# A change to a kernel

A Trainium2 kernel in raw Bass. Each change is traced through the code before it is run; then its result is given, and at the end why.

## The inputs

From the reference program:

~~~python
D_MODEL = 2048
BATCH = 1
SEQ = 256
DEPTH = 2
HEAD_DIM = 128
EPS = 1e-6
DN_QK_HEADS = 8
DN_V_HEADS = 16
DN_DK = 128
DN_DV = 128
DN_CONV = 4
DN_CHUNK = 64
SW_HEADS = 8
SW_PATTERNS = ((128, 1), (512, 4), (2048, 16))
SW_GROUPS = 3
SW_BLOCK = 128
ROPE_THETA = 500000.0
ROPE_DIM = HEAD_DIM // 4
SC_WIDTH = 3072
SC_CONV = 3
A_Q = DN_QK_HEADS * DN_DK
A_K = DN_QK_HEADS * DN_DK
A_V = DN_V_HEADS * DN_DV
A_Z = A_V
B_Q = SW_GROUPS * SW_HEADS * HEAD_DIM
B_K = SW_HEADS * HEAD_DIM
B_V = SW_HEADS * HEAD_DIM
B_Z = B_V
HYB_IN = A_Q + A_K + A_V + A_Z + 2 * DN_V_HEADS + B_Q + B_K + B_V + B_Z
HYB_MIX = A_V + B_V
N_EVEN = (DEPTH + 1) // 2
N_ODD = DEPTH // 2
DEPTH_2 = 1
SSM_WIDTH = D_MODEL // 2
SSM_GROUP = 16
SSM_GROUPS = SSM_WIDTH // SSM_GROUP
SSM_STATE = 64
DT_MIN = 0.001
DT_MAX = 0.1
ATTN_HEADS = 8
ATTN_WIDTH = ATTN_HEADS * HEAD_DIM
MOBA_BLOCK = 256
MOBA_TOPK = 3
Q_BLOCK = 128
REL_BUCKETS = 32
REL_MAX_DIST = 128
D_FF = 4 * D_MODEL
N_MOD = 6
NEG_INF = -1e30
def setup_inputs(seed=0):
    out = dict(first_inputs(seed))
    for name, value in second_inputs(seed + 1).items():
        if name != "x":
            out[name + "_2"] = value
    return out
def setup_inputs(seed=0):
    import zlib
    import numpy as np
    out = dict(_drawn_inputs(seed))
    spreads = {}
    factors = {'rel_bias_2': 3.609,
     'norm_mix_g_2': 8.0,
     'ssm_a_re_2': 64.0,
     'ssm_a_im_2': 64.0,
     'ssm_log_dt_2': 64.0,
     'ssm_b_re_2': 64.0,
     'ssm_b_im_2': 64.0,
     'ssm_c_re_2': 64.0,
     'ssm_c_im_2': 64.0,
     'w_glu_2': 2.712,
     'b_glu_2': 61.92,
     'norm_mlp_g_2': 6.132,
     'norm_final_g_2': 7.811}
    for name, (base, spread) in spreads.items():
        noise = np.random.default_rng([zlib.crc32(name.encode()), seed]).standard_normal(out[name].shape)
        drawn = base * np.exp(spread * noise) if base else spread * noise
        out[name] = __import__('jax').numpy.asarray(drawn.astype(out[name].dtype))
    for name, factor in factors.items():
        out[name] = (out[name] * factor).astype(out[name].dtype)
    return out
~~~

## The kernel

This version passes the check below. Parts that the changes do not touch are left out, as marked.

~~~python
import math
import numpy as np
import concourse.bass as bass
from concourse import mybir
P = 128
T = 256
D = 2048
KC = D // P
EPS = 1e-6
NEG = -1e30
F32 = mybir.dt.float32
F32R = mybir.dt.float32r
# ... lines 13 to 18 left out
PATTERNS = 3
SC_CHUNKS = 3072 // P
SSM_GROUPS = 64
SSM_P = 16
SSM_CHUNKS = SSM_GROUPS * SSM_P // P
# ... lines 24 to 29 stand in the diff
RING = 4
AHEAD = 3
POOL_ALL = (0, 1, 2, 3)
POOL_NONE = ()
POOL_REST = (1, 3)
# ... lines 35 to 42 left out
VEC_WIDTHS = [
    ("norm0", 16), ("norm1", 16), ("final1", 16), ("mix", 16), ("mlp", 16), ("final2", 16),
# ... lines 45 to 73 left out
def program(nc, stack, ins, out_d):
# ... lines 75 to 91 left out
    tmp = place("tmp", [P, 4, T])
# ... lines 93 to 110 left out
    def V(name, a=0, n=None):
        at, w = VEC[name]
        n = w - a if n is None else n
        if isinstance(a, int):
            return vec[:, at + a:at + a + n]
        return vec[:, bass.ds(at + a, n)]
# ... lines 117 to 120 left out
    sq0 = nc.alloc_sbuf_tensor_at("sq0", [P, KC, T], F32, offset=hid_at)
# ... lines 122 to 142 left out
    Em = place("Em", [P, 4, P])
# ... lines 144 to 260 left out
    side = stack.enter_context(nc.psum_tensor("side", [P, 2048], F32))
    ps0, ps1, ps2, ps3 = [side[:, 512 * n:512 * n + 512] for n in range(4)]
# ... lines 263 to 280 left out
    norm_sq, norm_acc, norm_sum, norm_var, norm_rn, norm_bc = (
# ... lines 282 to 291 left out
    def S(name):
        name = COUNTS_ON.get(name, name)
        if name not in Z:
            Z[name] = sem(name)
        return Z[name]
# ... lines 297 to 347 left out
    ATT_SLOT = [2 * (RING * q) for q, _ in ATT_GROUPS]
# ... lines 349 to 362 left out
    SQ_AT = {n: 7 * n for n in range(5)}
# ... lines 364 to 371 left out
    def four(ap):
        return ap.unsqueeze(1).to_broadcast([P, 4, ap.shape[1]])
    block = stack.enter_context(nc.Block())
    @block.sync
    def _(sp):
        for n in range(4):
            sp.dma_start(x[:, 4 * n:4 * n + 4, :], ins["x"][:, 4 * n:4 * n + 4, :]).then_inc(loads[f"x{n}"], 16)
        def slab(q, slot):
            if not (isinstance(q, int) and q == 0):
                wait_lo(sp, q - 1, slot)
            sp.dma_start(raw[:, slot, :], ins["stream"][4 * q + slot]).then_inc(raw_in[slot], 16)
        sp.dma_start(cst[:], ins["cst"]).then_inc(loads["first"], 16)
        slab(0, 0)
        sp.dma_start(vec[:], ins["vec"]).then_inc(loads["first"], 16)
        for slot in range(1, RING):
            slab(0, slot)
        sp.dma_start(hyc[:], ins["hyc"]).then_inc(loads["hyb"], 16)
        sp.dma_start(wab_at[:], ins["wab"]).then_inc(loads["hyb"], 16)
        with sp.Fori(1, Q_SC) as q:
            for slot in range(RING):
                slab(q, slot)
        def ada(t0, m, ring):
            sp.wait_ge(S("ada_used"), t0 + m + 1)
            t = (t0 + m) % ADA_RING if isinstance(t0, int) else m % ADA_RING
            sp.dma_start(ring[t][:, :], ins["ada"][t0 + m]).then_inc(ada_in[t], 16)
# ... lines 397 to 401 left out
        with sp.Fori(0, N_SC_ITER) as j:
            quads(Q_SC + 8 * j, 8, 20 * j, loads_at(ADA_SC))
        sp.wait_ge(S("cond"), 1)
        sp.dma_start(cond_dram, cond[:, :]).then_inc(loads["cond_out"], 16)
        for i in range(4):
            quads(Q_SCOUT + 3 * i, 3, T_SCOUT + 6 * i, loads_at(ADA_SCOUT))
        with sp.Fori(Q_U, Q_WO) as q:
            quads(q, 1, 0, {})
        for i in range(4):
            if i == 1:
                sp.wait_ge(S("mrg_lo"), 4)
                sp.wait_ge(loads["cond_out"], 16)
                sp.dma_start(cond[:, :], cond_dram).then_inc(loads["cond"], 16)
            quads(Q_WO + 2 * i, 2, T_WO, loads_at(ADA_WO, -8 * i), late_ada)
        with sp.Fori(Q_FF, Q_FF + 16) as q:
            quads(q, 1, 0, {})
        with sp.Fori(0, 8) as i:
            quads(Q_FF + 16 + 4 * i, 4, T_FF + 4 * i, loads_at(ADA_FF), late_ada)
        with sp.Fori(Q_FF + 48, Q_END + 1) as q:
# ... lines 421 to 428 stand in the diff
    def _(pe):
        mm = nc.tensor.matmul
        def group(g, q0, nslabs, rhs, ready, hook=None, slot0=0):
            for sl in range(nslabs):
                q, slot = q0 + sl // RING, sl % RING
# ... lines 434 to 436 left out
                for n in range(SLAB_N):
                    if sl == 0:
                        wait(pe, bank_freed, 4 * g + n - 3)
                    for k in range(SLAB_K):
                        at = (k * SLAB_N + n) * P
                        mm(G[n][:, :], wh[:, slot, at:at + P], rhs(sl * SLAB_K + k), start=sl == 0 and k == 0,
                           stop=False, skip_group_check=True)
                    for k in range(SLAB_K):
                        at = (k * SLAB_N + n) * P
                        last = sl == nslabs - 1 and k == SLAB_K - 1
                        op = mm(G[n][:, T:2 * T], wl[:, slot, at:at + P], rhs(sl * SLAB_K + k)[:, 0:T], start=False,
                                stop=last, skip_group_check=True)
# ... lines 449 to 460 left out
        def sums(n, src, j, first, last):
            for which, t in enumerate(src):
                for c in range(2):
                    op = mm(ps0[:, 2 * which + c:2 * which + c + 1], t[:, j, c * P:(c + 1) * P], ones[:, 0:1],
                            start=first and which == 0 and c == 0, stop=last, skip_group_check=True)
            return op
        def earlier(n):
            acc = (norm_bufs[n][0],) + ((yv,) if n == 2 else ())
            pe.wait_ge(S("acc_one"), n)
            sums(n, acc, 0, True, False)
        def busy(count):
            for _ in range(count):
# ... lines 473 to 487 stand in the diff
                at = c + 2 if n == 2 else c
                op = nc.tensor.transpose(ps1[:, c * P:(c + 1) * P], rn[:, at:at + 1].to_broadcast([P, P]), ident)
            op.then_inc(norm_bc, 1)
            if n == 2:
                for c in range(2):
# ... lines 493 to 505 stand in the diff
                op.then_inc(S("gate_pe"), 1)
            elif step == 1:
                pe.wait_ge(S("gate_dve"), 2)
                for c in range(2):
                    o = ps1[:, 32 * c:32 * c + 32]
                    mm(o, gsum[0:64, c * P:(c + 1) * P], H("sel")[0:64, :], start=True, stop=False,
                       skip_group_check=True)
                    op = mm(o, gsum[0:32, T + c * P:T + (c + 1) * P], H("sel")[0:32, :], start=False, stop=True,
                            skip_group_check=True)
                op.then_inc(S("gate_pe"), 1)
            elif step == 2:
                pe.wait_ge(S("gate_dve"), 5)
                for c in range(2):
                    mm(ps0[:, 16 * c:16 * c + 16], upper, gnat[:, :, c], start=True, stop=True)
                    op = mm(ps0[:, 32 + 16 * c:48 + 16 * c], ones, gnat[:, :, c], start=True, stop=True)
                op.then_inc(S("gate_pe"), 1)
        def delta(s, it):
            if s == 0:
                pe.wait_ge(S("d_sq"), it + 1)
                for a in range(2):
                    for c in range(2):
                        op = mm(ps0[:, 2 * a + c:2 * a + c + 1], sqq[:, a, c * P:(c + 1) * P], ones[:, 0:1],
                                start=True, stop=True)
                op.then_inc(S("p_norm"), 1)
            elif s == 1:
                pe.wait_ge(S("l_rn"), it + 1)
                for j in range(4):
                    nc.tensor.transpose(ps0[:, j * P:(j + 1) * P], rn[:, j:j + 1].to_broadcast([P, P]), ident)
                for j in range(4):
                    op = nc.tensor.transpose(ps1[:, j * P:(j + 1) * P], gsel[:, j:j + 1].to_broadcast([P, P]), ident)
                op.then_inc(S("p_bc"), 1)
            elif s == 2:
                pe.wait_ge(S("d_qk"), it + 1)
                for c in range(2):
                    qk_ = ps2[:, :].rearrange("p (a c i) -> p a c i", a=2, c=2)[:, :, c, :]
                    op = mm(qk_, qkv[:, 1, c * P:(c + 1) * P], qkv[:, 0:2, c * P:(c + 1) * P], start=True, stop=True)
                op.then_inc(S("p_kk"), 1)
            elif s == 3:
# ... lines 544 to 548 left out
                for j in range(4):
                    op = nc.tensor.transpose(ps1[:, j * P:(j + 1) * P],
                                             qkv[:, 2 + j // 2, (j % 2) * P:(j % 2 + 1) * P], ident)
                op.then_inc(S("p_nat"), 1)
            elif s == 10:
                pe.wait_ge(S("a_nat"), it + 1)
                pe.wait_ge(S("base_moved"), 96 * it + 128)
                for j in range(4):
                    op = mm(ps0[:, j * P:(j + 1) * P], gB[:, j, :], Em[:, j, :], start=True, stop=True)
                op.then_inc(S("p_N"), 1)
            elif s == 11:
                pe.wait_ge(S("d_N"), 2 * it + 1)
                for j in range(4):
                    left = Dm[:, j, :].rearrange("p (m two b) -> p m two b", two=2, b=BASE)[:, :, 0, :]
                    op = mm(ps0[:, j * 64:(j + 1) * 64], NT[:, j, :], left, start=True, stop=True)
                op.then_inc(S("p_W"), 1)
            elif s == 12:
                pe.wait_ge(S("d_W"), 4 * it + 1)
                for j in range(4):
                    op = nc.tensor.transpose(ps1[:, j * P:(j + 1) * P], Dm[:, j, :], ident)
                op.then_inc(S("p_E"), 1)
            elif s == 13:
                pe.wait_ge(S("a_E"), it + 1)
                for j in range(4):
                    op = mm(ps0[:, j * P:(j + 1) * P], gB[:, j, :], Em[:, j, :], start=True, stop=True)
                op.then_inc(S("p_N"), 1)
            elif s == 14:
                pe.wait_ge(S("d_N"), 2 * it + 2)
                for j in range(4):
                    op = mm(ps1[:, j * P:(j + 1) * P], NT[:, j, :], Dm[:, j, :], start=True, stop=True)
                op.then_inc(S("p_W"), 1)
            elif s == 15:
                pe.wait_ge(S("d_W"), 4 * it + 2)
                for j in range(4):
                    op = mm(ps0[:, j * P:(j + 1) * P], NT[:, j, :], Wm[:, j, :], start=True, stop=True)
                op.then_inc(S("p_W"), 1)
            elif s == 16:
                pe.wait_ge(S("d_W"), 4 * it + 3)
                for j in range(4):
                    op = mm(ps1[:, j * P:(j + 1) * P], Wm[:, j, :], NT[:, j, :], start=True, stop=True)
                op.then_inc(S("p_W"), 1)
            elif s == 17:
                pe.wait_ge(S("d_W"), 4 * it + 4)
                for v in range(2):
                    mm(ps2[:, v * P:(v + 1) * P], Em[:, 2 * v, :], rhsv[:, 2 * v, :], start=True, stop=True)
                    op = mm(ps2[:, (2 + v) * P:(3 + v) * P], kb[:, 2 * v + 1, :], Em[:, 2 * v + 1, :],
                            start=True, stop=True)
                op.then_inc(S("p_v0"), 1)
            elif s == 18:
                pe.wait_ge(S("a_v0"), it + 1)
                for v in range(2):
                    op = mm(ps0[:, v * P:(v + 1) * P], kd[:, v, :], vn0[:, v, :], start=True, stop=True)
                op.then_inc(S("p_S"), 1)
            elif s == 19:
                pe.wait_ge(S("d_S"), it + 1)
                for v in range(2):
                    o = ps0[:, (2 + v) * P:(3 + v) * P]
                    mm(o, Em[:, 2 * v + 1, :], rhsv[:, 2 * v + 1, :], start=True, stop=False)
                    op = mm(o, wTn[:, v, :], Sst[:, v, :], start=False, stop=True)
                op.then_inc(S("p_v1"), 1)
            elif s == 20:
                pe.wait_ge(S("d_v1"), it + 1)
                for v in range(2):
                    mm(ps1[:, 2 * v * P:(2 * v + 1) * P], vn0[:, v, :], gA[:, 2 * v, :], start=True, stop=True)
                    o = ps1[:, (2 * v + 1) * P:(2 * v + 2) * P]
                    mm(o, Sst[:, v, :], qe[:, v, :], start=True, stop=False)
                    op = mm(o, vn1[:, v, :], gA[:, 2 * v + 1, :], start=False, stop=True)
                op.then_inc(S("p_o"), 1)
            elif s == 21:
                pe.wait_ge(S("a_o"), it + 1)
                for j in range(4):
                    op = mm(ps2[:, j:j + 1], sqo[:, j, :], ones[:, 0:1], start=True, stop=True)
                op.then_inc(S("p_osum"), 1)
            elif s == 22:
                pe.wait_ge(S("l_orn"), it + 1)
                for j in range(4):
                    op = nc.tensor.transpose(ps2[:, j * P:(j + 1) * P], rn[:, 4 + j:5 + j].to_broadcast([P, P]), ident)
                op.then_inc(S("p_obc"), 1)
        def attn(k, it):
            if k == 1:
                pe.wait_ge(bank_freed, 12 * it + 12)
                for c in range(2):
                    op = nc.tensor.transpose(ps3[:, c * P:(c + 1) * P], bb[:, 4, c * P:(c + 1) * P], ident)
                op.then_inc(S("bp_vn"), 1)
            elif k == 2:
                pe.wait_ge(S("b_vn"), it + 1)
                pe.wait_ge(S("b_rope"), it + 1)
                for a in range(PATTERNS):
                    op = mm(ps3[:, a * P:(a + 1) * P], bb[:, a, 0:P], bb[:, 3, 0:P], start=True, stop=True)
                op.then_inc(S("bp_s"), 1)
            elif k == 3:
                pe.wait_ge(S("b_s"), 3 * it + 1)
                for a in range(2):
                    op = mm(ps3[:, a * T:(a + 1) * T], bb[:, a, P:T], bb[:, 3, :], start=True, stop=True)
                op.then_inc(S("bp_s"), 1)
            elif k == 4:
                pe.wait_ge(S("b_s"), 3 * it + 2)
                mm(ps3[:, 0:T], bb[:, 2, P:T], bb[:, 3, :], start=True, stop=True).then_inc(S("bp_s"), 1)
            elif k == 6:
                pe.wait_ge(S("b_p"), it + 1)
                for j in range(3):
                    op = nc.tensor.transpose(ps3[:, j * P:(j + 1) * P], Pb[:, j * P:(j + 1) * P], ident)
                op.then_inc(S("bp_pt"), 1)
            elif k == 7:
                pe.wait_ge(S("b_pt"), it + 1)
                mm(ps3[:, 0:T], vnat[:, 0:P], PT[:, 0:T], start=True, stop=False, skip_group_check=True)
                mm(ps3[:, P:T], vnat[:, P:T], PT[:, T:T + P], start=False, stop=True,
                   skip_group_check=True).then_inc(S("bp_o"), 1)
        def heads(it):
            def hook(slot):
                if slot in DELTA_AT:
                    delta(DELTA_AT[slot], it)
# ... lines 661 to 666 stand in the diff
            group(gi, 2 * gi, 8, xs_of, xs_wait(0), lambda slot: gates(GATE_PE.get(slot)), 16 * gi)
        pe.wait_ge(loads["hyb"], 32)
        with pe.Fori(1, QK_HEADS) as h:
            for gi in range(3):
                group(3 * h + gi, 6 * h + 2 * gi, 8, xs_of, lambda sl: None, heads(h - 1), 16 * gi)
# ... lines 672 to 703 left out
        def before_ssm(slot):
            if slot == 8:
                pe.wait_ge(loads["tables"], 32)
                mm(ps0[0:8, :], rel_sb[:, :], L("onehot")[0:32, :], start=True, stop=True).then_inc(S("tp_set"), 1)
            elif 24 <= slot < 28:
# ... lines 709 to 714 left out
                mm((ps1, ps0)[n % 2][:, :], L("flip"), toep[:, 2 * n:2 * n + 2, :], start=True, stop=True
# ... lines 716 to 721 left out
        def readout(two):
# ... lines 723 to 727 left out
            for w in range(2):
                for b in range(2):
                    for e in range(2):
                        q = b + 2 * e
                        op = mm(ps1[32 * q:32 * q + 32, 0:T], cpad[:, w, 64 * q + 32 * par:64 * q + 32 * par + 32],
                                crs[:, b, e, w, :], start=(par == 0 and w == 0), stop=(par == 1 and w == 1),
                                skip_group_check=True)
            op.then_inc(S("mp_y"), 2)
        def ssm(slot):
# ... lines 737 to 740 left out
            if o % 6 == 0:
# ... lines 742 to 745 left out
                for w in range(2):
                    for e in range(2):
                        rows = slice(32 * (i % 2 + 2 * e), 32 * (i % 2 + 2 * e) + 32)
                        op = mm(bu[:, e, w, :], lbt[j % 2][rows, w, i // 2, :], uT[rows, j, :], start=True, stop=True)
# ... lines 750 to 760 left out
        def moba(slot):
# ... lines 762 to 767 left out
            if k == 0:
# ... lines 769 to 772 left out
                mm(ps0[:, P:3 * P], q_[:, P:T], k_, start=True, stop=True).then_inc(S("tp_s"), 1)
# ... lines 774 to 827 left out
    def _(act):
        A = nc.scalar.activation
# ... lines 830 to 837 left out
        def split(q, slot, _):
# ... lines 839 to 841 left out
            A(wh[:, slot, :], raw[:, slot, :], ACT.Copy).then_inc(hi_ready, 1)
        def evac(g, q_end, half=None):
            for n in range(SLAB_N) if half is None else (2 * half, 2 * half + 1):
# ... lines 845 to 849 left out
                A(tmp[:, n, :], G[n][:, T:2 * T], ACT.Copy).then_inc(tmp_ready, 1)
        def squares(n, i):
# ... lines 852 to 856 left out
            for j in range(4):
# ... lines 858 to 866 left out
                if last or j == 3:
                    op.then_inc(norm_sq, 1)
# ... lines 869 to 885 left out
        for q in range(4):
            act.wait_ge(loads[f"x{q}"], 16)
            A(sq0[:, 4 * q:4 * q + 4, :], x[:, 4 * q:4 * q + 4, :], ACT.Square).then_inc(norm_sq, 1 if q < 3 else 4)
# ... lines 889 to 893 left out
        def gates(step):
            if step == 0:
                act.wait_ge(loads["hyb"], 32)
                A(wab2[:, :, 0:32], wab_at[:, :, :], ACT.Copy).then_inc(S("gate_act"), 1)
            elif step == 1:
                act.wait_ge(S("gate_dve"), 3)
                A(gt[:, 1, :], gt[:, 0, :], ACT.Exp, scale=-1.0).then_inc(S("gate_act"), 1)
                A(gt[:, 3, :], gt[:, 2, :], ACT.Exp, scale=-1.0).then_inc(S("gate_act"), 1)
                A(gt[:, 5, :], V("a_log"), ACT.Exp).then_inc(S("gate_act"), 1)
# ... lines 903 to 909 left out
        def conv(slot, h):
            if slot == 30:
                act.wait_ge(S("d_conv"), h + 1)
                A(th[:, :, :], qkv[:, :, :], ACT.Tanh, scale=0.5).then_inc(S("a_tanh"), 1)
# ... lines 914 to 916 left out
        def delta(s, it):
            if s == 0:
                act.wait_ge(bank_freed, 12 * it + 8)
                A(th[:, 2:4, :], zz[:, :, :], ACT.Tanh, scale=0.5).then_inc(S("a_z"), 1)
            elif s == 1:
                act.wait_ge(S("d_gB"), it + 1)
                for j in range(4):
                    v, c = j // 2, j % 2
                    op = A(gB[:, j, :], gB[:, j, :], ACT.Exp, scale=-1.0, bias=gcum[:, 2 * it + v, c:c + 1])
                op.then_inc(S("a_decB"), 1)
                act.wait_ge(S("d_gm"), it + 1)
                A(eg[:, :, :], ps1[:, :].rearrange("p (v c i) -> p v c i", v=2, c=2)[:, :, 1, :],
# ... lines 929 to 933 left out
            elif s == 3:
# ... lines 935 to 937 left out
                for j in range(4):
                    v, c = j // 2, j % 2
                    if c == 1:
                        A(kb[:, j, :], ps0[:, c * P:(c + 1) * P], ACT.Copy, scale=bexp[:, 2 * it + v, c:c + 1])
                    A(rhsv[:, j, :], ps1[:, j * P:(j + 1) * P], ACT.Copy, scale=bhalf[:, 2 * it + v, c:c + 1])
                for v in range(2):
                    op = A(kd[:, v, :], ps0[:, 0:P], ACT.Copy, scale=kdecf[:, 2 * it + v, 0:1])
# ... lines 945 to 952 left out
            elif s == 9:
                act.wait_ge(S("base_moved"), 96 * it + 96)
                act.dma_start(Dm[:, :, :], matrices(D_dram)).then_inc(S("base_moved"), 16)
                act.dma_start(Em[:, :, :], matrices(E_dram)).then_inc(S("base_moved"), 16)
            elif s == 12:
                act.wait_ge(S("p_E"), it + 1)
                A(Em[:, :, :], ps1[:, :], ACT.Copy).then_inc(S("a_E"), 1)
            elif s == 17:
                act.wait_ge(S("p_v0"), it + 1)
                A(vn0[:, :, :], ps2[:, 0:2 * P], ACT.Copy)
                A(wTn[:, :, :], ps2[:, 2 * P:4 * P], ACT.Copy, scale=-1.0).then_inc(S("a_v0"), 1)
            elif s == 20:
                act.wait_ge(S("p_o"), it + 1)
                A(osb[:, :, :], ps1[:, :], ACT.Copy)
                A(sqo[:, :, :], ps1[:, :], ACT.Square).then_inc(S("a_o"), 1)
            elif s == 22:
                act.wait_ge(S("ya"), it + 1)
                A(hid[:, bass.ds(2 * it, 2), 0:T], yh[:, :, :].rearrange("p j i -> p (j i)"), ACT.Copy
                  ).then_inc(S("ya_hi"), 1)
        def attn(k, it):
            if k == 0:
                act.wait_ge(bank_freed, 12 * it + 12)
                A(bth[:, :], bb[:, 5, :], ACT.Tanh, scale=0.5).then_inc(S("ba_z"), 1)
            elif k == 1:
                act.wait_ge(S("bp_vn"), it + 1)
                A(vnat[:, :], ps3[:, 0:T], ACT.Copy).then_inc(S("b_vn"), 1)
# ... lines 979 to 983 left out
            elif k == 6:
                act.wait_ge(S("bp_pt"), it + 1)
                A(PT[:, :], ps3[:, 0:384], ACT.Copy).then_inc(S("b_pt"), 1)
            elif k == 7:
                act.wait_ge(S("yb"), it + 1)
                A(hid[:, 16 + it, 0:T], yb[:, :], ACT.Copy).then_inc(S("yb_hi"), 1)
# ... lines 990 to 996 left out
        def hyb(h, hook=None):
            for gi in range(3):
                walk(6 * h + 2 * gi, 8, split, hook, 16 * gi, POOL_NONE,
                     tail=lambda half: evac(3 * h + gi, 6 * h + 2 * gi + 2, half), tail_at=HEADS_ACT)
# ... lines 1001 to 1007 stand in the diff
            conv(slot, 0)
        def both(h):
            before = heads(h - 1)
            def hook(slot):
# ... lines 1012 to 1019 left out
        for gi in range(4):
            walk(Q_OUTA + 2 * gi, 8, split, heads(7) if gi < 3 else None, 16 * gi, POOL_NONE)
            if gi == 3:
                act.wait_ge(S("first_done"), 1)
                act.dma_start(cond[:, :], ins["cond"].to_broadcast([P, D])).then_inc(loads["cond"], 16)
        for i in range(4):
            walk(Q_OUTB + i, 4, split)
            squares(1, i)
            if i == 0:
                act.wait_ge(loads["cond"], 16)
                A(cond_t[:, :], cond[:, :], ACT.Tanh, scale=0.5).then_inc(S("cond_t"), 1)
        def sc_round(j, hook=None):
# ... lines 1032 to 1035 left out
            A(sth[:, :, :], cc[:, :, :], ACT.Tanh, scale=0.5).then_inc(S("sca_t"), 1)
            act.wait_ge(S("sc_y"), j + 1)
            A(hid[:, 4 * j:4 * j + 4, 0:T] if isinstance(j, int) else hid[:, bass.ds(4 * j, 4), 0:T],
              yv[:, :, :], ACT.Copy).then_inc(S("sc_hi"), 1)
# ... lines 1040 to 1042 left out
        A(trg[:, 0, :], V("log_dt"), ACT.Exp).then_inc(S("s_act"), 1)
# ... lines 1044 to 1058 left out
        def angles(pair):
            act.wait_ge(S("m_cs"), QK_HEADS + pair)
            for e in range(2):
                op = A(ang[:, e, :], L("iota"), ACT.Copy, scale=freq[:, group_of(pair, e):group_of(pair, e) + 1])
            link(op)
            A(turn[:, :, :], ang[:, :, :], ACT.Identity, bias=L("magic")).then_inc(S("m_k"), 1)
        def tables(pair):
            act.wait_ge(S("m_r"), QK_HEADS + pair + 1)
            wait(act, S("m_crs"), QK_HEADS + pair - 1)
            A(CS[:, pair % 2, :, 1, :], turn[:, :, :], ACT.Sin, scale=-TURN)
            link(A(ang[:, :, :], turn[:, :, :], ACT.Abs))
            A(CS[:, pair % 2, :, 0, :], ang[:, :, :], ACT.Sin, scale=-TURN, bias=L("quarter")).then_inc(S("m_cs"), 1)
        def states(j):
            wait(act, S("mp_bt"), QK_HEADS + j)
            A(bs[:, 0, :], bb1[:, j * P:(j + 1) * P], ACT.Copy)
            A(bs[:, 1, :], bb2[:, j * P:(j + 1) * P], ACT.Copy).then_inc(S("m_bs"), 1)
        def outputs(j):
# ... lines 1076 to 1079 left out
            for w in range(2):
                for par in range(2):
                    op = A(cpad[:, w, :].rearrange("p (q s) -> p q s", s=64)[:, :, 48 * par:48 * par + 16],
                           sC[:, w, 8 * j + par:8 * j + 8:2, :], ACT.Copy, scale=L("nsgn") if w == 0 else -1.0)
            op.then_inc(S("m_cp"), 1)
        def gelu(j, k):
            if k == 1:
                act.wait_ge(S("m_y"), QK_HEADS + j + 1)
                link(A(yg[:, :], yt[:, :], ACT.Square))
                A(yg[:, :], yg[:, :], ACT.Identity, scale=0.044715, bias=ones[:, 0:1]).then_inc(S("m_sq"), 1)
            elif k == 3:
                act.wait_ge(S("m_in"), QK_HEADS + j + 1)
                A(yg[:, :], yg[:, :], ACT.Tanh, scale=math.sqrt(2 / math.pi)).then_inc(S("m_t"), 1)
            elif k == 5:
                act.wait_ge(S("m_yg"), QK_HEADS + j + 1)
                A(hid2[:, 16 + j, 0:T], uT[:, j, :], ACT.Copy).then_inc(S("m_hi"), 1)
# ... lines 1096 to 1152 left out
        def glu(i, step):
# ... lines 1154 to 1158 left out
            elif step == 7:
                act.wait_ge(S("glu_y"), i + 1)
                A(hid2[:, 4 * i:4 * i + 4, 0:T], uT[:, 4 * i:4 * i + 4, :], ACT.Copy).then_inc(S("glu_hi"), 1)
# ... lines 1162 to 1169 left out
        def moba(slot):
# ... lines 1171 to 1198 left out
            if k == 1:
# ... lines 1200 to 1203 left out
                A(mvn[:, :], ps1[:, 0:T], ACT.Copy)
# ... lines 1205 to 1208 left out
            elif k == 5:
                act.wait_ge(S("bp_pt"), B_HEADS + h + 1)
                A(mPT[:, :], ps2[:, 0:384], ACT.Copy).then_inc(S("b_pt"), 1)
            elif k == 7:
# ... lines 1213 to 1215 left out
                A(hid2[:, 8 + h, 0:T], ps3[:, 0:T], ACT.Copy).then_inc(S("t_hi"), 1)
        for n, (q, count) in enumerate(ATT_GROUPS):
            walk(Q_ATT + q, count, split, moba, ATT_SLOT[n],
                 tail=lambda half: evac(G_ATT + n, Q_ATT + q + count // RING, half), tail_at=HEADS_ACT)
            if n >= 4:
                act.wait_ge(loads["gate"], 16 * (n - 3))
                A(sgA[:, :, :], sgA[:, :, :], ACT.Tanh, scale=0.5).then_inc(S("p_t"), 1)
        def merge(i):
            def hook(slot):
# ... lines 1225 to 1231 left out
                elif slot == 1:
# ... lines 1233 to 1235 left out
                    A(sgm[i % 2][:, :, :], sgm[i % 2][:, :, :], ACT.Tanh, scale=0.5).then_inc(S("mg_t"), 1)
            return hook
        for i in range(4):
# ... lines 1239 to 1241 left out
            A(hid2[:, 16 + 4 * i:20 + 4 * i, 0:T], smm[i % 2][:, :, :], ACT.Copy, scale=0.5).then_inc(S("mrg_hi"), 1)
# ... lines 1243 to 1245 left out
        def ff_in(c, i, hook=None):
# ... lines 1247 to 1249 left out
            A(hid2[:, 4 * i:4 * i + 4, 0:T] if isinstance(i, int) else hid2[:, bass.ds(4 * i, 4), 0:T],
              mt[:, :, :], ACT.Copy).then_inc(S("ff_hi"), 1)
# ... lines 1252 to 1262 left out
            with act.Fori(0, 4) as i:
                ff_out(c, i)
        with act.Fori(0, 4) as i:
            ff_in(FF_QUARTERS - 1, i)
# ... lines 1267 to 1272 stand in the diff
            if slot not in mine:
                return
            pool.wait_ge(hi_ready, 4 * q + slot + 1)
            if not (isinstance(q, int) and q == 0):
# ... lines 1277 to 1283 left out
        def heads(it):
            def hook(slot):
# ... lines 1286 to 1291 left out
                if ATTN_AT.get(slot) == 0:
                    qk = bb[0:32, 0:4, :]
                    cosb, sinb = (H(n)[0:32, :].unsqueeze(1).to_broadcast([32, 4, T]) for n in ("cos", "sin"))
                    pool.wait_ge(S("b_half"), it + 1)
                    nc.gpsimd.tensor_tensor(rb[:, :, :], rb[:, :, :], sinb, ALU.mult)
                    nc.gpsimd.tensor_tensor(qk, qk, cosb, ALU.mult).then_inc(S("b_cos"), 1)
                    pool.wait_ge(S("b_cos"), it + 1)
                    nc.gpsimd.tensor_tensor(qk, qk, rb[:, :, :], ALU.add).then_inc(S("b_rope"), 1)
                if s == 21:
                    pool.wait_ge(S("d_onrm"), it + 1)
# ... lines 1302 to 1310 stand in the diff
        with pool.Fori(1, QK_HEADS) as h:
            for gi in range(3):
                walk(6 * h + 2 * gi, 8, split, heads(h - 1), 16 * gi, POOL_NONE)
        for gi in range(3):
            walk(Q_OUTA + 2 * gi, 8, split, heads(7), 16 * gi, POOL_NONE)
        norm(1)
        norm(2)
        norm(3)
# ... lines 1319 to 1324 stand in the diff
        steps = [0]
        def link(op):
            steps[0] += 1
            op.then_inc(dve_step, 1)
            dve.wait_ge(dve_step, steps[0])
# ... lines 1330 to 1339 left out
        def add(g, n, out):
            dve.wait_ge(tmp_ready, 4 * g + n + 1)
            tt(out, G[n][:, 0:T], tmp[:, n, :], ALU.add).then_inc(bank_freed, 1)
# ... lines 1343 to 1346 left out
        def into_x(g, q_end, i, half, out, base, gate=None):
            two = (2 * half, 2 * half + 1)
            for n in two:
# ... lines 1350 to 1354 left out
                if gate is None:
                    op = tt(tmp[:, n, :], G[n][:, 0:T], base[:, k, :], ALU.add)
                else:
                    op = stt(tmp[:, n, :], G[n][:, 0:T], mod[:, gate + k:gate + k + 1], base[:, k, :], ALU.mult, ALU.add)
                op.then_inc(tmp_ready, 1)
            for n in two:
                k = 4 * i + n
                dve.wait_ge(tmp_ready, 4 * g + n + 1)
                if gate is None:
                    op = tt(out[:, k, :], G[n][:, T:2 * T], tmp[:, n, :], ALU.add)
                else:
                    op = stt(out[:, k, :], G[n][:, T:2 * T], mod[:, gate + k:gate + k + 1], tmp[:, n, :],
                             ALU.mult, ALU.add)
                op.then_inc(bank_freed, 1)
        def accumulate(n, i):
            acc, sq = norm_bufs[n]
            dve.wait_ge(norm_sq, SQ_AT[n] + i)
# ... lines 1372 to 1386 left out
        def variance(n):
            dve.wait_ge(norm_sum, n + 1)
            if n == 2:
                ts(nrm[:, 0:2], ps0[:, 0:2], 1.0 / D, EPS, ALU.mult, ALU.add)
                link(ts(nrm[:, 4:6], ps0[:, 0:2], EPS / D, EPS * EPS, ALU.mult, ALU.add))
                stt(nrm[:, 2:4], ps0[:, 2:4], 1.0 / D, nrm[:, 4:6], ALU.mult, ALU.add).then_inc(norm_var, 1)
            else:
                ts(nrm[:, 0:2], ps0[:, 0:2], 1.0 / D, EPS, ALU.mult, ALU.add).then_inc(norm_var, 1)
        def scaled(n, w, s):
            if s == 0:
                dve.wait_ge(norm_bc, n + 1)
            wait(dve, xs_ready, 8 * n + s - 1 if s >= 2 else 0)
            for j in range(2):
                k = 2 * s + j
                op = stt(norm_y_buf[n][:, 2 * (s % 2) + j, :], x[:, k, :], w[:, k:k + 1], ps1[:, 0:T], ALU.mult, ALU.mult)
            op.then_inc(norm_y, 1)
        def low_of(n, s):
# ... lines 1404 to 1409 left out
            else:
                for j in range(2):
                    k = 2 * s + j
                    op = stt(lo[:, j, :], y[:, j, :], shift_of(n)[:, k:k + 1], hi[:, j, :].bitcast(F32),
                             ALU.add, ALU.subtract)
            op.then_inc(xs_ready, 1)
        def scaling(n, w, between=None):
# ... lines 1417 to 1420 left out
                    low_of(n, slot // 2 + 2)
            for s in range(3):
                scaled(n, w, s)
                if s > 0:
                    low_of(n, s - 1)
# ... lines 1426 to 1438 stand in the diff
        link(nc.vector.memset(cb[:, :, :], 0.0))
        def ch(row):
            return gt[:, row, :].rearrange("p (c h) -> p c h", c=2)
        def hc(t):
            return t[:, :, :].rearrange("p h c -> p c h")
        def gates(step):
# ... lines 1445 to 1451 left out
            elif step == 2:
                dve.wait_ge(S("gate_pe"), 2)
                pv = ps1[:, 0:64].rearrange("p (c a h) -> p c a h", c=2, a=2)
                link(nc.vector.tensor_copy(ch(0), pv[:, :, 0, :]))
                link(tt(ch(4), pv[:, :, 1, :], V("dt_bias").rearrange("p (c h) -> p c h", c=2), ALU.add))
                stt(gt[:, 2, :], gt[:, 4, :], -1.0, gt[:, 4, :], ALU.mult, ALU.max).then_inc(S("gate_dve"), 1)
# ... lines 1458 to 1464 left out
            elif step == 4:
                dve.wait_ge(S("gate_act"), 5)
                link(stt(gt[:, 4, :], gt[:, 4, :], 0.0, gt[:, 3, :], ALU.max, ALU.add))
                stt(hc(gnat), ch(5), -1.0, ch(4), ALU.mult, ALU.mult).then_inc(S("gate_dve"), 1)
# ... lines 1469 to 1477 left out
        def conv(slot, h):
            if slot in TAP_AT:
# ... lines 1480 to 1482 left out
                for n in range(4):
                    w = V("dn_conv", 16 * h + 4 * n + tap, 1)
# ... lines 1485 to 1487 left out
                    else:
                        op = stt(qkv[:, n, :], src, w, qkv[:, n, :], ALU.mult, ALU.add)
# ... lines 1490 to 1493 left out
            elif slot == 35:
                dve.wait_ge(S("a_tanh"), h + 1)
                stt(qkv[:, :, :], th[:, :, :], 1.0, qkv[:, :, :], ALU.add, ALU.mult).then_inc(S("d_silu"), 1)
        def forward(first, end):
            for k in range(first, end):
                n = BASE - 1 - k
                w = dW[:, 0:n * k].rearrange("p (r c) -> p r c", r=n)
                link(tt(w, dA[:, k + 1:BASE, k:k + 1].to_broadcast([32, n, k]),
                        dT[:, k:k + 1, 0:k].to_broadcast([32, n, k]), ALU.mult))
                link(tt(dT[:, k + 1:BASE, 0:k], dT[:, k + 1:BASE, 0:k], w, ALU.subtract))
        def delta(s, it):
            if s == 0:
# ... lines 1506 to 1508 left out
                stt(zs[:, :, :], th[:, 2:4, :], 1.0, zz[:, :, :], ALU.add, ALU.mult)
            elif s == 1:
                dve.wait_ge(S("p_bc"), it + 1)
                pv = ps1[:, :].rearrange("p (j i) -> p j i", j=4)
                tt(gB[:, :, :], pv, four(H("mask_s")), ALU.add).then_inc(S("d_gB"), 1)
                stt(qkv[:, 0, :], qkv[:, 0, :], DK_SCALE, ps0[:, 0:T], ALU.mult, ALU.mult)
                tt(qkv[:, 1, :], qkv[:, 1, :], ps0[:, T:2 * T], ALU.mult).then_inc(S("d_qk"), 1)
                tt(gA[:, :, :], pv, four(H("mask_t")), ALU.add).then_inc(S("d_gm"), 1)
            elif s == 2:
                dve.wait_ge(S("p_kk"), it + 1)
                dve.wait_ge(S("a_decB"), it + 1)
                for j in range(4):
                    v, c = j // 2, j % 2
                    op = stt(gB[:, j, :], ps2[:, (2 + c) * P:(3 + c) * P], beta[:, 2 * it + v, c:c + 1], gB[:, j, :],
                             ALU.mult, ALU.mult)
                op.then_inc(S("d_A"), 1)
            elif s == 3:
                dve.wait_ge(S("a_dec"), it + 1)
                two = gA[:, :, :].rearrange("p (v c) i -> p v (c i)", v=2)
                tt(two, ps2[:, 0:2 * P].unsqueeze(1).to_broadcast([P, 2, 2 * P]), two, ALU.mult)
# ... lines 1529 to 1566 left out
            elif s == 21:
                dve.wait_ge(S("p_osum"), it + 1)
                ts(nrm[:, 4:8], ps2[:, 0:4], 1.0 / P, EPS, ALU.mult, ALU.add).then_inc(S("d_onrm"), 1)
# ... lines 1570 to 1578 left out
        def attn(k, it):
# ... lines 1580 to 1610 left out
            elif k == 7:
                dve.wait_ge(S("bp_o"), it + 1)
                stt(yb[:, :], ps3[:, 0:T], 0.5, bzs[:, :], ALU.mult, ALU.mult).then_inc(S("yb"), 1)
# ... lines 1614 to 1670 left out
        for i in range(4):
# ... lines 1672 to 1674 left out
            def hook(slot):
                if i >= 2 and slot == 3:
                    accumulate(1, i)
                elif i == 1 and slot == 3:
                    dve.wait_ge(S("cond_t"), 1)
                    dve.wait_ge(S("ada_used"), ADA_RING)
                    stt(cond[:, :], cond_t[:, :], 1.0, cond[:, :], ALU.add, ALU.mult).then_inc(S("cond"), 1)
# ... lines 1682 to 1707 left out
        def sc_round(j):
            restart()
            for gi in range(4):
# ... lines 1711 to 1721 left out
                elif gi == 3:
                    dve.wait_ge(S("sca_t"), j + 1)
                    link(stt(cc[:, :, :], sth[:, :, :], 1.0, cc[:, :, :], ALU.add, ALU.mult))
                    stt(yv[:, :, :], yv[:, :, :], 0.5, cc[:, :, :], ALU.mult, ALU.mult).then_inc(S("sc_y"), 1)
# ... lines 1726 to 1824 left out
        def turns(pair):
            dve.wait_ge(S("m_k"), QK_HEADS + pair + 1)
            stt(turn[:, :, :], turn[:, :, :], MAGIC, ang[:, :, :], ALU.subtract, ALU.subtract).then_inc(S("m_r"), 1)
# ... lines 1828 to 1832 left out
        def before_ssm(slot):
            scale2(slot)
            if slot == 11:
                dve.wait_ge(S("x_bc"), 1)
                dve.wait_ge(norm_y, 24)
                nc.vector.tensor_copy(xbc[:, :], ps2[:, 0:T]).then_inc(S("x_kept"), 1)
# ... lines 1839 to 1845 left out
            elif 24 <= slot < 28:
                n = slot - 24
                dve.wait_ge(S("tp_set"), n + 2)
                nc.vector.tensor_copy(btab[:, 2 * n:2 * n + 2, :],
                                      (ps1, ps0)[n % 2][:, :].rearrange("p (a i) -> p a i", a=2)).then_inc(S("t_set"), 1)
# ... lines 1851 to 1859 left out
        def gelu(j, k):
            if k == 0:
                dve.wait_ge(S("mp_y"), QK_HEADS + 4 * j + 4)
                stt(yt[:, :], uT[:, j, :], V("ssm_d", j, 1), ps1[:, 0:T], ALU.mult, ALU.add).then_inc(S("m_y"), 1)
# ... lines 1864 to 1866 left out
            elif k == 4:
                dve.wait_ge(S("m_t"), QK_HEADS + j + 1)
                stt(uT[:, j, :], yg[:, :], 1.0, yt[:, :], ALU.add, ALU.mult).then_inc(S("m_yg"), 1)
# ... lines 1870 to 1924 left out
        def gated(n):
# ... lines 1926 to 1928 left out
            stt(o, sgA[:, :, :], 1.0, o, ALU.add, ALU.mult).then_inc(S("p_s"), 1)
# ... lines 1930 to 1969 left out
        for i in range(4):
# ... lines 1971 to 1978 left out
            link(stt(mt[:, :, :], sgm[i % 2][:, :, :], 1.0, mt[:, :, :], ALU.add, ALU.mult))
# ... lines 1980 to 1983 left out
            stt(o[:, :, T:2 * T], m_[:, :, :], 0.5, o[:, :, 0:T].bitcast(F32), ALU.mult, ALU.subtract
# ... lines 1985 to 1988 left out
        for i in range(4):
# ... lines 1990 to 1993 left out
            def out(half):
                if i == 3 and half == 0:
                    mods(72, 80)
                    link(stt(norm_g[:, :], mod[:, 64:80], 1.0, V("mlp"), ALU.add, ALU.mult))
# ... lines 1998 to 2004 left out
        variance(3)
        scale3 = scaling(3, norm_g)
        def ff_in(c, i, hook=None):
# ... lines 2008 to 2013 left out
            stt(mt[:, :, :], fx[:, :, :], 0.0, fx[:, :, :], ALU.max, ALU.mult).then_inc(S("ff"), 1)
# ... lines 2015 to 2055 left out
        for i in range(4):
# ... lines 2057 to 2060 left out
            def hook(slot):
                if slot in (7, 9, 11, 13):
                    k = 4 * i + (slot - 7) // 2
                    stt(x[:, k, :], fsum[:, k, :], mod[:, 80 + k:81 + k], x[:, k, :], ALU.mult, ALU.add
                        ).then_inc(S("x_sum"), 1)
                elif i >= 2 and slot == 5:
                    accumulate(4, i)
# ... lines 2068 to 2078 stand in the diff
    return out
def constant_tables():
    i = np.arange(P)
    r, c = i[:, None], i[None, :]
    f = np.float32
# ... lines 2084 to 2122 left out
    for tabs, widths in ((cst, CONST_WIDTHS), (hyc, HYB_CONST_WIDTHS), (ltc, LATE_CONST_WIDTHS)):
        for name, w in widths:
            assert tabs[name].shape == (P, w), (name, tabs[name].shape)
        out.append(np.ascontiguousarray(np.concatenate([tabs[name] for name, _ in widths], 1), dtype=f))
# ... lines 2127 to 2207 left out
~~~

## The check

Each version is built for the chip and then run in the instruction-level simulator with its race detector on. The run must end, and the outputs must be finite and agree with the reference within bounds. A version can fail by a data race, a semaphore race, a deadlock, NaN or inf, wrong values, a read of memory that it has not written, or a refusal by the build. The simulator fills memory that was never written with NaN and refuses most reads of bytes that still belong to an earlier tile.

## Change 1, to the kernel above

~~~diff
--- before.py
+++ after.py
@@ -24,6 +24,7 @@
 FF_QUARTERS = 4
 DK_SCALE = float(P) ** -0.5
 BASE = 16
+WARM = 10
 SLAB_K = 2
 SLAB_N = 4
 SLAB = SLAB_K * SLAB_N * P
@@ -421,8 +422,11 @@
             quads(q, 1, 0, {})
         for slot in range(RING):
             sp.wait_ge(raw_in[slot], 16 * (Q_END + 1))
-        for k in range(4):
-            sp.wait_ge(S("out_ready"), k + 1)
+        for k in (0, 1, 3, 2):
+            if k == 3:
+                sp.wait_ge(S("out_last"), 1)
+            else:
+                sp.wait_ge(S("out_ready"), k + 1)
             sp.dma_start(out_d[:, 4 * k:4 * k + 4, :], x[:, 4 * k:4 * k + 4, :]).then_inc(S("out_stored"), 16)
         sp.wait_ge(S("out_stored"), 64)
     @block.tensor
@@ -473,15 +477,18 @@
                 mm(ps3[:, 0:CST_N], ones, cst[:, :], start=True, stop=True, skip_group_check=True)
         def norm(n):
             if n == 0:
+                pe.wait_ge(norm_sq, SQ_AT[1])
+                for j in range(12, 16):
+                    sums(0, (sq0,), j, j == 12, False)
                 pe.wait_ge(S("sq_sum"), 1)
-                op = sums(0, (sq0,), 0, True, True)
+                op = sums(0, (sq0,), 0, False, True)
             else:
                 sq = (norm_bufs[n][1],) + ((wsq,) if n == 2 else ())
                 for j in range(4):
                     pe.wait_ge(norm_sq, SQ_AT[n] + 4 + j)
                     op = sums(n, sq, j, False, j == 3)
             op.then_inc(norm_sum, 1)
-            if 0 < n < 4:
+            if n < 4:
                 busy(1)
             pe.wait_ge(norm_rn, n + 1)
             for c in range(2):
@@ -493,13 +500,13 @@
                     op = nc.tensor.transpose(ps2[:, c * P:(c + 1) * P], rn[:, c:c + 1].to_broadcast([P, P]),
                                              ident)
                 op.then_inc(S("x_bc"), 1)
-            if 0 < n < 4:
+            if n < 4:
                 busy(3)
         def at_slot(when, what):
             return lambda slot: what() if slot == when else None
         def gates(step):
             if step == 0:
-                pe.wait_ge(S("l_half"), 2)
+                pe.wait_ge(S("l_half"), 3)
                 pe.wait_ge(S("gate_dve"), 1)
                 for k in range(KC):
                     op = mm(ps0[:, :], wab2[:, k, :], xs[:, k, :], start=(k == 0), stop=(k == KC - 1))
@@ -661,6 +668,9 @@
                 if slot in ATTN_AT:
                     attn(ATTN_AT[slot], it)
             return hook
+        pe.wait_ge(S("l_half"), 1)
+        for _ in range(WARM):
+            mm(ps3[:, :], Em[:, 0, :], Em[:, :, :], start=True, stop=True, skip_group_check=True)
         pe.wait_ge(loads["first"], 32)
         norm(0)
         for gi in range(3):
@@ -1001,7 +1011,7 @@
         def first_head(slot):
             scale0(slot)
             if slot == 18:
-                act.wait_ge(S("l_half"), 3)
+                act.wait_ge(S("l_half"), 4)
                 act.dma_start(matrices(D_dram), Dm[:, :, :]).then_inc(S("base_moved"), 16)
                 act.dma_start(matrices(E_dram), Dm[:, :, :]).then_inc(S("base_moved"), 16)
             gates(GATE_ACT.get(slot))
@@ -1267,6 +1277,12 @@
         for i in range(4):
             walk(Q_FF + 16 * (FF_QUARTERS - 1) + 8 + 2 * i, 8, split)
             squares(4, i)
+            for k in range(4 * i, 4 * i + 4):
+                act.wait_ge(norm_sq, SQ_AT[4] + (i + 1 if i < 3 else k - 8))
+                op = A(x[:, k, :], x[:, k, :], ACT.Copy, scale=V("final2", k, 1))
+            op.then_inc(S("x_weighed"), 1)
+        act.wait_ge(norm_bc, 5)
+        A(tmp[:, 0, :], ps1[:, 0:T], ACT.Copy).then_inc(S("rn_kept"), 1)
     @block.gpsimd
     def _(pool):
         def split(q, slot, mine):
@@ -1302,9 +1318,10 @@
                     nc.gpsimd.tensor_tensor(rn[:, 4:8], nrm[:, 4:8], mhalf[:, 4:8], ALU.pow
                                             ).then_inc(S("l_orn"), 1)
             return hook
+        nc.gpsimd.memset(Em[:, :, :], 1.0).then_inc(S("l_half"), 1)
         nc.gpsimd.memset(mhalf[:, :], -0.5).then_inc(S("l_half"), 1)
         nc.gpsimd.memset(wab2[:, :, 64:P].bitcast(F32), 0.0).then_inc(S("l_half"), 1)
-        pool.wait_ge(S("l_half"), 2)
+        pool.wait_ge(S("l_half"), 3)
         norm(0)
         nc.gpsimd.memset(Dm[:, :, :], 0.0).then_inc(S("l_half"), 1)
         pool.wait_ge(S("gate_dve"), 6)
@@ -1319,6 +1336,10 @@
         with pool.Fori(0, 64) as i:
             walk(Q_FF + i, 4, split)
         norm(4)
+        pool.wait_ge(S("x_weighed"), 4)
+        pool.wait_ge(S("rn_kept"), 1)
+        o = x[:, 12:16, :]
+        nc.gpsimd.tensor_tensor(o, o, tmp[:, 0:1, :].to_broadcast([P, 4, T]), ALU.mult).then_inc(S("out_last"), 1)
     @block.vector
     def _(dve):
         tt, ts, stt = nc.vector.tensor_tensor, nc.vector.tensor_scalar, nc.vector.scalar_tensor_tensor
@@ -1426,13 +1447,13 @@
                     if between is not None:
                         between(s)
             return hook
-        for q in range(1, 4):
+        for q in range(1, 3):
             dve.wait_ge(norm_sq, q + 1)
             link(tt(sq0[:, 0:4, :], sq0[:, 0:4, :], sq0[:, 4 * q:4 * q + 4, :], ALU.add))
         link(tt(sq0[:, 0:2, :], sq0[:, 0:2, :], sq0[:, 2:4, :], ALU.add))
         tt(sq0[:, 0, :], sq0[:, 0, :], sq0[:, 1, :], ALU.add).then_inc(S("sq_sum"), 1)
+        variance(0)
         split(0, 0, POOL_NONE)
-        variance(0)
         dve.wait_ge(loads["first"], 32)
         ts(dnh[:, 0:1], V("dn_norm"), 0.5, None, ALU.mult).then_inc(setup, 1)
         scale0 = scaling(0, V("norm0"), lambda s: split(0, s, POOL_NONE))
@@ -2068,11 +2089,10 @@
             walk(Q_FF + 16 * (FF_QUARTERS - 1) + 8 + 2 * i, 8, split, hook, tail=out, tail_at=INTO_X)
         variance(4)
         dve.wait_ge(norm_bc, 5)
-        for q in range(4):
-            for j in range(4):
-                k = 4 * q + j
-                op = stt(x[:, k, :], x[:, k, :], V("final2", k, 1), ps1[:, 0:T], ALU.mult, ALU.mult)
-            op.then_inc(S("out_ready"), 1)
+        dve.wait_ge(S("x_weighed"), 4)
+        for q in range(3):
+            o = x[:, 4 * q:4 * q + 4, :]
+            tt(o, o, ps1[:, 0:T].unsqueeze(1).to_broadcast([P, 4, T]), ALU.mult).then_inc(S("out_ready"), 1)
 def _pad_cols(a, n=P):
     out = np.zeros((n, a.shape[1]), np.float32)
     out[:a.shape[0]] = a
~~~

### Trace

1. The diff, in order.
   - `WARM = 10` is new.
   - SP stores in order 0, 1, 3, 2, with k=3 on the new `out_last`.
   - PE `norm(0)` waits `norm_sq >= SQ_AT[1]`, sums sq0 chunks 12..15 into ps0, then chunk 0.
   - `busy(1)` and `busy(3)` also run for n=0 (ps3).
   - The PE gates wait becomes `l_half >= 3`.
   - PE waits `l_half >= 1`, then runs ten warm matmuls from Em into ps3.
   - The ACT `first_head` wait becomes `l_half >= 4`.
   - ACT scales x by `final2` in place (`x_weighed`) and copies ps1 to `tmp[:, 0, :]` (`rn_kept`).
   - Pool adds an Em memset and a final multiply of x[12:16] (`out_last`).
   - DVE's first loop is `range(1, 3)`, and `variance(0)` moves ahead of `split(0, 0)`.
   - The final DVE loop becomes three `tensor_tensor` ops reading ps1.

2. Does `l_half` still count correctly? The Pool increments are Em 1, mhalf 2, wab2 3, Dm 4. Pool `norm(0)` waits 3, so mhalf and wab2 are covered. PE gates need wab2, which is 3. ACT stores Dm after 4. PE's wait for 1 is met first by the Em memset, since the Pool queue is FIFO. The printed waits all shift by one as required.

3. Warm matmuls: the stationary operand is Em[:, 0, :], [128,128], and the moving one is Em[:, :, :], 512 columns. The output is 512 fp32, one full bank. Each result is 128 and is never read. Later writes to ps3 start their own groups on PE. The first later Em writer is ACT's DMA at delta step 9, far behind PE semaphores that ACT has waited on. The values are written before they are read.

4. Is the sum in `norm(0)` complete? ACT increments `norm_sq` by 1, 1, 1, 4, giving 7, and `SQ_AT[1] = 7`. PE therefore starts after all four Squares. At j=12 the first matmul (c=0) has `start=True` and clears the bank's bits. c=1 then overwrites, and j=13..15 accumulate. DVE folds chunks 4..7 at `norm_sq >= 2` and 8..11 at `>= 3`, then 4 to 2 to 1 chunks. PE adds chunk 0 after `sq_sum` with start False and stop True. All 16 chunks are counted once.

5. DVE no longer waits for `norm_sq >= 4`. Does it still follow the x3 load before `scaled` reads x[12:16]? ACT waits on x3, then `norm_sq` reaches 7, PE waits for it, and `norm_bc` releases DVE. The chain holds.

6. Moved `variance(0)`: it needs `norm_sum`, which PE raises after `loads["first"] >= 32` and `sq_sum`. SP issues cst, slab (0,0) and vec with no wait on DVE, and `sq_sum` comes earlier on DVE. There is no cycle. `busy` for n=0 reads cst after its load and writes only ps3.

7. In-place scaling on ACT: `SQ_AT[4] = 28`. For i=0, 1, 2 the waits are 29, 30, 31. For k=12..15 they are 32, 33, 34, 35. The PE waits `SQ_AT[4] + 4 + j` are also 32..35, matching one increment per last square. So each x[:, k, :] has been squared before it is overwritten. The into_x writes precede the squares. DVE hooks touch only their own i's chunks, before the tail of that i. A [P,1] scale with Copy is already used, as in `scale=bexp[...]`. `x_weighed` reaches 4 once per i.

8. Stores: `out_ready` reaches 1, 2, 3 for q=0, 1, 2, and SP waits 1, 2, then `out_last`, then 3. The `out_stored` total is 64. Pool multiplies x[12:16] from SBUF operands only, after `x_weighed >= 4` and `rn_kept >= 1`. DVE touches x[0:12]. The regions are disjoint.

9. Reuse of tmp[:, 0, :]: DVE's last reads in `into_x` precede `variance(4)`, and then come norm_var, Pool, norm_rn, PE and norm_bc. ACT's write follows `norm_bc >= 5`, so it is ordered.

10. Who reads ps1 at the end? ACT: `act.wait_ge(norm_bc, 5)`, then `A(tmp[:, 0, :], ps1[:, 0:T], ACT.Copy)`. DVE: `dve.wait_ge(norm_bc, 5)`, `dve.wait_ge(S("x_weighed"), 4)`, then `tt(o, o, ps1[:, 0:T]...)` three times. Does anything order one against the other? `x_weighed` reaches 4 on ACT before the ps1 copy is issued, so it does not cover the copy. `rn_kept` is raised by the copy, but only Pool waits for it. ACT does not wait for `out_ready`.

11. Both engines are thus released by the same PE increment. `x_weighed` may come before or after `norm_bc`. Even if it is the later one, ACT's copy follows directly behind it while DVE starts. The DVE ops are 1024 elements each, and the copy is 256. They read the same columns of one bank on all four quadrants. The Trainium skill's PSUM page states that ScalarE and VectorE accesses to one bank and quadrant must be kept apart, reads against reads included. It says such a pair raises PSUM_COLLISION and mostly returns wrong data.

12. Does the existing code keep such pairs apart? In delta step 1, DVE reads ps1 for gB and gA and increments `d_gm`, and ACT waits for `d_gm` before its Exp from ps1. In `add`, DVE waits for `tmp_ready`, raised by ACT's copy from the same G bank. The new ending has no such wait.

13. Weighing: the start-up sums, the `l_half` renumbering, the `norm_sq` waits, the tmp reuse and the store order all close. The ACT and DVE reads of ps1 after `norm_bc` 5 remain unordered in one bank, and their overlap is nearly certain. What stays uncertain is whether the detector counts two reads as a conflict. The forecast is a failure by a PSUM bank conflict at the final normalisation, after an otherwise correct run.

Verdict before the run: it fails with a data race (chance of passing: 35 in 100).

### Result

The version failed with a data race.

~~~text
PsumBankConflict: PSUM bank conflict (core 0): DVE READ(side) and the earlier Activation READ(side) both use PSUM bank 5, partitions 0-31, and nothing orders them: the earlier instruction is Activation instruction #2194 and engine DVE is only synchronized with Activation instructions through #2193.
Prior Instruction I-15648 : ACT Activation wait:S[norm_bc]>=5 out=[dt.float32@tmp_53_set:[[1024, 128], [1, 256]]] in=[dt.float32@side_set+512:[[2048, 128], [1, 256]], 0, 1, 0] func=ActivationFunctionType.Copy  update:S[rn_kept]++1
Current Instruction I-21043 : DVE TensorTensor wait:S[x_weighed]>=4 out=[dt.float32@x_65_set:[[4096, 128], [1, 1024]]] in=[dt.float32@x_65_set:[[4096, 128], [1, 1024]], dt.float32@side_set+512:[[2048, 128], [0, 4], [1, 256]]] op=AluOpType.mult  update:S[out_ready]++1
~~~

## Trying a fix

Step 10 found this: the earlier read is ACT's copy of `side_set+512`, #2194, and DVE's `x_weighed` wait reaches only #2193. The repair can order the two ps1 reads; a DVE wait on `rn_kept` does so with the increment the copy already makes.

~~~diff
--- before.py
+++ after.py
@@ -2091,4 +2091,5 @@
         dve.wait_ge(norm_bc, 5)
         dve.wait_ge(S("x_weighed"), 4)
+        dve.wait_ge(S("rn_kept"), 1)
         for q in range(3):
             o = x[:, 4 * q:4 * q + 4, :]
~~~

All three DVE multiplies now follow the completed ACT copy, so no ps1 read of one engine can meet the other's. ACT's copy depends on `norm_bc` and its own scaling, never on `out_ready`, so no cycle arises, and Pool still sees `rn_kept` at 1. The remaining risk is a later fault in the Pool multiply or the stores, or wrong values. Those regions are disjoint and their waits appear complete, so a pass is likely. Chance of passing: 90 in 100.

The patched version passed the check.

The run confirms that the `rn_kept` wait removes the conflict and that the whole ending meets the check; the patched version was not run on a chip. It cures the fault. It gives up only the overlap of ACT's 256-column copy with the start of DVE's multiplies, and it leaves DVE's `x_weighed` wait redundant, since `rn_kept` comes later on the same ACT queue. Pool's multiply may still overlap DVE's. No other printed place needs mending.

## Why change 1 failed

Two engines that access one PSUM bank in the same quadrant need an order between them, even when both only read. The rule comes from the Trainium skill's PSUM page, so on a chip the two reads, when they overlap, would raise the collision error and mostly return wrong data (not run). Before the change, ACT had no read of `ps1` at this ending; DVE alone read the broadcast row.

The trace in hindsight. The forecast was right. Steps 10 and 11 decided it: DVE's `x_weighed` wait does not cover the copy, and `norm_bc` 5 releases both readers. The run settles the doubt in step 13 whether "the detector counts two reads as a conflict"; it does. Step 13's "nearly certain" overlap is an estimate that no run shows; the checker needs only the missing order. Step 3's claim about the DMA being "far behind PE semaphores" and step 9's account of the last `into_x` reads and of Pool's `norm` rest partly on left-out lines. The patched version leaves those places unchanged and passes.

To carry over. When a change gives a second engine an access to a PSUM bank that another engine already reads or writes, check that a wait on the increment of a compute instruction or a drain at or after one access orders the other, or that the two use different banks or different quadrants. An increment raised just before the new access does not cover it.
